# A change to a kernel

A Trainium2 kernel in raw Bass. Each change is traced through the code before it is run; then its result is given, and at the end why.

## The inputs

From the reference program:

~~~python
D_MODEL = 1024
BATCH = 1
SEQ = 256
DEPTH = 2
HEAD_DIM = 64
A_HEADS = 8
B_HEADS = 8
M_HEADS = 4
M_HEAD_DIM = 128
BRANCH_WIDTH = 512
N_BRANCH = 3
MOBA_BLOCK = 256
MOBA_TOPK = 3
IDX_HEADS = 8
IDX_DIM = 64
IDX_TOPK_MAX = 256
N_MEM = 256
ROPE_THETA = 500000.0
ROT_FRACTION = 4
Q_BLOCK = 128
RMS_EPS = 1e-6
IN_WIDTHS = (
    BRANCH_WIDTH, BRANCH_WIDTH, BRANCH_WIDTH, BRANCH_WIDTH,
    BRANCH_WIDTH, BRANCH_WIDTH, BRANCH_WIDTH, BRANCH_WIDTH,
    IDX_HEADS * IDX_DIM, IDX_DIM, IDX_HEADS,
    BRANCH_WIDTH, BRANCH_WIDTH,
    N_BRANCH * D_MODEL,
)
IN_COLS = sum(IN_WIDTHS)
GLA_HEADS = 4
GLA_WIDTH = GLA_HEADS * HEAD_DIM
GLA_GATE_RANK = 16
GLA_TAU = 16.0
GLA_CHUNK = 64
RWKV_HEADS = 4
RWKV_WIDTH = RWKV_HEADS * HEAD_DIM
RWKV_DECAY_RANK = 64
RWKV_ICLR_RANK = 64
RWKV_VRES_RANK = 32
RWKV_GATE_RANK = 160
RWKV_GN_EPS = 64e-5
NSA_HEADS = 8
NSA_KV_HEADS = 2
NSA_WIDTH = NSA_HEADS * HEAD_DIM
NSA_KV_WIDTH = NSA_KV_HEADS * HEAD_DIM
NSA_CMP_BLOCK = 32
def setup_inputs(seed=0):
    out = dict(first_inputs(seed))
    for name, value in second_inputs(seed + 1).items():
        if name != "x":
            out[name + "_2"] = value
    return out
def setup_inputs(seed=0):
    import zlib
    import numpy as np
    out = dict(_drawn_inputs(seed))
    spreads = {}
    factors = {'norm_g': 3.803,
     'mem_norm_g': 8.0,
     'final_g': 2.699,
     'gla_w_a2_2': 3.524,
     'gla_b_a_2': 8.0,
     'gla_ln_w_2': 7.358,
     'gla_ln_b_2': 8.0,
     'rwkv_mu_vres_2': 3.957,
     'rwkv_w2_2': 8.0,
     'rwkv_a0_2': 8.0,
     'rwkv_v0_2': 8.0,
     'rwkv_k_k_2': 40.163,
     'rwkv_k_a_2': 6.683,
     'rwkv_ln_w_2': 8.0,
     'rwkv_ln_b_2': 33.752,
     'nsa_pos_k_2': 64.0,
     'nsa_pos_v_2': 47.053}
    for name, (base, spread) in spreads.items():
        noise = np.random.default_rng([zlib.crc32(name.encode()), seed]).standard_normal(out[name].shape)
        drawn = base * np.exp(spread * noise) if base else spread * noise
        out[name] = jnp.asarray(drawn.astype(out[name].dtype))
    for name, factor in factors.items():
        out[name] = (out[name] * factor).astype(out[name].dtype)
    return out
~~~

## The kernel

This version passes the check below. Parts that the changes do not touch are left out, as marked.

~~~python
from contextlib import ExitStack
import numpy as np
import concourse.bass as bass
from concourse import mybir
P = 128
F32 = mybir.dt.float32
F32R = mybir.dt.float32r
ALU = mybir.AluOpType
ACT = mybir.ActivationFunctionType
AX_X = mybir.AxisListType.X
D = 1024
S = 256
NT = S // P
KC = D // P
DEPTH = 2
HALF = 512
BR = 512
HD = 64
# ... lines 19 to 22 left out
AQ, AK, AV, AG, BQ, BK, BV, BG, IQ = [BR * i for i in range(9)]
# ... lines 24 to 31 left out
SPLIT = 4
class Count:
    def __init__(self, ctx, nc, name):
        self.sem = ctx.enter_context(nc.semaphore(name))
# ... lines 36 to 38 left out
    def at(self, k):
        return self.sem, self.base + k
# ... lines 41 to 55 left out
    def done(self, ins, signal=None):
        c = signal or self.chain
        ins.then_inc(c.sem, 1)
        c.n += 1
        self.open[c] = c.n
    def settle(self):
        for c, n in self.open.items():
            self.eng.wait_ge(c.sem, n)
        self.open = {}
class Weights:
    def __init__(self, ctx, nc, chip):
        self.nc, self.chip = nc, chip
# ... lines 68 to 74 left out
    def add(self, layer, steps, sums, plain=()):
# ... lines 76 to 89 left out
    def begin(self, s):
        return self.first[self.layer, s]
# ... lines 92 to 164 left out
class Banks:
# ... lines 166 to 174 left out
    def at(self, use, layer=None):
        return self.index[self.layer if layer is None else layer, use]
    def fill(self, pe, use):
        self.index.setdefault((self.layer, use), self.filled.n)
        i, n = self.at(use), len(self.aps)
        assert self.filled.n == i, (use, i, self.filled.n)
        if i >= n:
            pe.wait_ge(self.emptied[i % n].sem, i // n)
        return self.aps[i % n]
# ... lines 184 to 189 left out
    def full(self, ins):
        ins.then_inc(self.filled.sem, 1)
        self.filled.n += 1
    def wait_filled(self, eng, use, layer=None):
        eng.wait_ge(self.filled.sem, self.at(use, layer) + 1)
    def read(self, eng, use, layer=None):
        self.wait_filled(eng, use, layer)
        return self.aps[self.at(use, layer) % len(self.aps)]
    def taken(self, eng, use):
        i, n = self.at(use), len(self.aps)
        eng.wait_ge(self.emptied[i % n].sem, i // n + 1)
    def drained(self, eng, use, layer=None):
        i, n = self.at(use, layer), len(self.aps)
        for k in range(max(0, i - n + 1), i + 1):
            eng.wait_ge(self.emptied[k % n].sem, k // n + 1)
    def empty(self, lane, ins, use, layer=None):
        i, n = self.at(use, layer), len(self.aps)
        c = self.emptied[i % n]
        c.n = i // n
        lane.done(ins, c)
# ... lines 210 to 224 left out
        self.ctx, self.nc, self.offset = ctx, nc, {}
# ... lines 226 to 230 left out
class Chip:
# ... lines 232 to 242 left out
        self.ps = ctx.enter_context(nc.psum_tensor("ps", [P, 8, HALF], F32))
    def bank(self, i):
        return self.ps[:, i, :]
# ... lines 246 to 268 left out
    PJ.add(l, [(s, t) for s in STEPS1 for t in range(NT)])
# ... lines 270 to 291 left out
def first_layers(ctx, nc, chip, A, W, PJ, TP, layers=DEPTH):
    with ExitStack() as place:
        sb = Places(place, nc)
        H = sb("H", [P, NT, IN1])
# ... lines 296 to 330 left out
        chip.xg = xg
# ... lines 332 to 336 left out
        chip.xg_ok = xg_ok
# ... lines 338 to 353 left out
        def turned(b, n=2):
            return b[:, 0:n * S].rearrange("p (c t) -> p c t", c=n)
        for l in range(layers):
# ... lines 357 to 360 left out
            if True:
# ... lines 362 to 386 left out
                def _(pe):
# ... lines 388 to 407 left out
                    def step(s):
                        for n in range(W.end(s) - W.begin(s) + 1):
                            step_part(s, n)
# ... lines 411 to 483 left out
                    for k in range(max(len(LATE_PARTS), len(GROUPS1) + 2)):
# ... lines 485 to 496 left out
                        if k == len(IDX):
                            TP.drained(pe, ("q", 1, 1))
# ... lines 499 to 505 left out
                    TP.drained(pe, ("y", 5))
# ... lines 507 to 510 left out
                    def m_parts(i):
                        return lambda: pe.wait_ge(*m_hi.at(i + 1)), lambda: TP.taken(pe, ("m", i))
# ... lines 513 to 527 left out
                def _(act):
# ... lines 529 to 545 left out
                    def token_factor():
                        if l == 0:
                            act.wait_ge(x_in.sem, 16)
                        else:
                            PJ.drained(act, (("out", 1), NT - 1), l - 1)
# ... lines 551 to 555 left out
                    def take(s, t):
                        b = PJ.read(act, (s, t))
                        if s[0] == "in":
                            c0, w = COLS1[s[1]]
                            act.wait_ge(*h_rs.at(1))
                            PJ.empty(lane, nc.scalar.activation(H[:, t, c0:c0 + w], b[:, 0:w],
                                                                ACT.Sigmoid if s in TAIL_STEPS else ACT.Copy,
                                                                scale=st[:, 0, t:t + 1]), (s, t))
                        else:
                            act.wait_ge(mem_rs.sem, 1)
                            PJ.empty(lane, nc.scalar.activation(KV[:, t, s[1] * HALF:(s[1] + 1) * HALF], b[:, 0:HALF], ACT.Copy,
                                                                scale=mst[:, 0, t:t + 1]), (s, t))
# ... lines 568 to 572 left out
                    for s in [("mem", 0), ("mem", 1)] + [("in", j) for j in EARLY]:
                        for n in range(KC // 2):
# ... lines 575 to 578 left out
                            if s == ("in", EARLY[0]) and n == KC // 2 - 1:
                                TP.drained(act, ("h", 3))
                            pace(s, n)
                    for k in range(max(len(LATE_PARTS), len(GROUPS1) + 2)):
# ... lines 583 to 607 left out
                        if k < len(IDX):
# ... lines 609 to 611 left out
                            lane.done(nc.scalar.activation(sm[:, k % 2], scb, ACT.Relu,
                                                           scale=float(HD) ** -0.5), sc_read)
# ... lines 614 to 633 left out
                    for j, n in ((0, 2), (0, 3), (1, 0), (1, 1)):
                        pace(("out", j), n)
                        if (j, n) == (0, 2) and not last_layer:
                            act.wait_ge(*m_ok.at(2 * NT))
                            for k in range(KC):
                                lane.done(nc.scalar.activation(mn_hi[:, k, :], chip.memT[:, k, :], ACT.Copy,
                                                               scale=gv[:, l + 1, KC + k:KC + k + 1]), mn_hi_ok)
                @block.vector
                def _(dve):
# ... lines 643 to 687 left out
                    def rope(c0, nh):
                        X = H[:, :, c0:c0 + nh * HD].rearrange("p t (h d) -> p t h d", d=HD)
# ... lines 690 to 713 left out
                    PJ.drained(dve, (("in", 9), 1))
# ... lines 715 to 719 left out
                    for j, c0 in ((4, None), (5, BQ), (0, None), (1, AQ)):
# ... lines 721 to 723 left out
                        if c0 is not None:
                            PJ.drained(dve, (("in", j), 1))
# ... lines 726 to 801 left out
                    PJ.drained(dve, (("in", LATE[-1]), 1))
# ... lines 803 to 843 left out
GLR, GQ, GK, GV, GG = 1088, 1104, 1360, 1616, 1872
NKC, NKS, NKW, NQ, NVC, NVS, NVW, NGT = 2128, 2256, 2384, 2512, 3024, 3152, 3280, 3408
# ... lines 846 to 855 left out
CH = 64
LEVELS = 6
M_STRICT, M_INCL, M_EYE, M_BELOW = 6, 7, 8, 9
# ... lines 859 to 863 left out
SUMS2 = [(k, t, g) for k in range(2) for t in range(NT) for g in range(2)]
G2 = len(GROUPS2)
# ... lines 866 to 872 left out
    PJ.add(L, [(s, t) for s in STEPS2 if s[0] in ("gt", "up", "dn") or s[0] == "in" and s[1] not in (4, 5) for t in range(NT)])
# ... lines 874 to 899 left out
def second_layers(ctx, nc, chip, A, out, W, PJ, TP, NB_, CB, units_banks, ST, OB, layers=DEPTH):
    with ExitStack() as place:
        sb = Places(place, nc)
        x, xT, masks = chip.x, chip.xT, chip.masks
        H = sb("H2", [P, NT, IN2])
        H_lo = sb.over("H2_low", "H2", [P, NT, IN2])
        OT = xT
        arena = sb("arena", [P, 10240])
        FT = sb("FT", [P, len(WIN), S])
        LD = sb("LD", [P, 4, S])
        CUM = sb("CUM", [P, 4, S])
        EP = sb("EP", [P, 4, S])
# ... lines 912 to 933 left out
        KPt = H[:, :, NQ:NQ + HALF]
        VT = H[:, :, NKC:NKC + S]
        Us = H[:, :, GG:GG + S]
        Y = H[:, :, GQ:GQ + HALF]
        PTf = LD[:, 0:2, :]
        Wb, Qb = (EE[:, n:n + 2, :].rearrange("p c (u d) -> p (c u) d", d=CH) for n in (0, 2))
        SP = [sb("SP", [P, 4, P]), LD[:, 2:4, :].rearrange("p a (b n) -> p (a b) n", b=2)]
# ... lines 941 to 959 left out
        PN = carve("rec", [2, 2, S])
        RB, RK = carve("rec", [8, P]), carve("rec", [8, P])
        qT = carve("rec", [4, S])
        KT = carve("rec", [2, S])
        TT, T_, LA, AK = (carve("rec", [8, P]) for _ in range(4))
# ... lines 965 to 969 left out
        ln = carve("ffn", [4, D])
        sg = EE.rearrange("p (t c) s -> p t (c s)", t=2)
        scb, ptb, ob = chip.bank(4), chip.bank(5), chip.bank(0)
        ev, before = {}, {}
        def E(name):
            if name not in ev:
                ev[name] = Count(ctx, nc, "e_" + name)
            return ev[name]
# ... lines 978 to 980 left out
        def turned(b, n=2):
            return b[:, 0:n * S].rearrange("p (c t) -> p c t", c=n)
# ... lines 983 to 987 left out
        def last_of(s):
            return max(a for a in range(G2) if GROUPS2[a][:3] == s)
        def half(u, par):
            return u[:, 4 * par:4 * par + 4, :]
        for l in range(layers):
          L = DEPTH + l
          ctx.next_layer()
          XB = units_banks[l]
          for u in (PJ, TP, NB_, CB, XB, ST, OB, W):
              u.layer = L
          spare = [nc.alloc_sbuf_tensor_at(f"spare{l}_{n}", [P, 4 * HALF], F32,
                                           offset=chip.parts_at + 4 * 4 * HALF * ((W.kth[W.begin(("out_nsa", 0))] + n) % SPLIT))
                   for n in range(SPLIT)]
          VV = spare[1][:, 0:1024].rearrange("p (u n) -> p u n", u=8)
          gl = [spare[1][0:2 * NC, 1024 + 512 * n:1536 + 512 * n] for n in range(2)]
          pc = spare[2][:, 0:256].rearrange("p (t h n) -> p t h n", t=NT, h=8)
# ... lines 1004 to 1014 left out
          if True:
# ... lines 1016 to 1039 left out
            def _(pe):
# ... lines 1041 to 1063 left out
                def first_product(n, t):
                    W.multiply(pe, ("in", 0), n, by_feature(xT), by_feature(x_lo), [t], parts_in=(
                        lambda: pe.wait_ge(*E("x_high").at(2 * t + n // 2 + 1)), lambda: TP.taken(pe, ("x", t, n // 2))))
# ... lines 1067 to 1069 left out
                def small(use, w, rhs, nk=1):
# ... lines 1071 to 1073 left out
                            ins = pe.matmul(b[:, c * S:(c + 1) * S], sw[:, w + k, c * P:(c + 1) * P], rhs[k], start=(k == 0), stop=(k == nk - 1))
                    TP.full(ins)
                def head_sums(use, ready):
                    b = TP.fill(pe, (use,))
                    pe.wait_ge(*E(ready).at(2))
                    TP.full(pe.matmul(b[:, :], chip.ones[:], TM2.rearrange("p c s -> p (c s)"), start=True, stop=True))
                def units(use, par, X, R):
                    b = XB.fill(pe, (use, par))
                    r = slice(64 * par, 64 * par + 64)
                    for n in range(4):
                        c, t = n // 2, n % 2
                        ins = pe.matmul(b[:, n, :], X[r, c, t * P:(t + 1) * P], R[r, c, t * P:(t + 1) * P], start=True, stop=True)
                    XB.full(ins)
                def in_step_1(n):
                    if n == 1:
                        PJ.drained(pe, (("in", 0), 1))
                        turn_f(0)
                    if n == 3:
                        turn_f(1)
                def in_step_2(n):
                    if n == 1:
                        PJ.drained(pe, (("in", 1), 1))
# ... lines 1096 to 1098 left out
                def in_step_3(n):
                    if n == 1:
                        PJ.drained(pe, (("in", 2), 1))
# ... lines 1102 to 1112 left out
                def in_step_4(n):
                    if n == 1:
                        PJ.drained(pe, (("in", 3), 1))
# ... lines 1116 to 1134 left out
                def in_step_6(n):
# ... lines 1136 to 1142 left out
                    if n == 3:
                        NB_.drained(pe, (("in", 5), 1))
# ... lines 1145 to 1147 left out
                def compress(kv, i):
                    item = W.begin(("cmp", kv)) + i // 4
                    if i == 0:
                        if kv == 0:
                            CB.fill(pe, (("cmp", 1)))
                            PJ.drained(pe, (("in", 6), 1))
# ... lines 1154 to 1177 left out
                def scores(a):
# ... lines 1179 to 1183 left out
                    else:
                        NB_.drained(pe, (("in", 5), 1))
# ... lines 1186 to 1201 left out
                def values(a):
# ... lines 1203 to 1206 left out
                    if a == 0:
                        CB.drained(pe, ("cmp", 1))
                    elif q == 0:
                        pe.wait_ge(*E("o_read").at(s))
# ... lines 1211 to 1217 left out
                def block_scores():
                    pe.wait_ge(*E("sc_read").at(G2))
# ... lines 1220 to 1225 left out
                def block_turn_p():
                    pe.wait_ge(*E("pc_exp").at(1))
                    pe.wait_ge(*E("pt").at(G2))
# ... lines 1229 to 1231 left out
                def block_values(t):
                    pe.wait_ge(*E("o_read").at(len(SUMS2) + t))
                    if t == 0:
                        pe.wait_ge(*E("pt").at(G2 + 1))
                        TP.taken(pe, ("kvc",))
                    ins = pe.matmul(ob[:, :], PTc[:, t, :], vblk.rearrange("p h d -> p (h d)"), start=True, stop=True)
                    ins.then_inc(*E("o_full").up())
                def nsa(a):
                    if a < G2:
                        scores(a)
                    if 0 <= a - 1 < G2:
                        turn_p(a - 1)
                    if 0 <= a - 2 < G2:
                        values(a - 2)
                def gla(n):
                    for par in range(2):
                        if par == 0 and n:
                            pe.wait_ge(*E("pn").at(n))
                        units(("g", n), par, *((FT[:, F_GK:F_GK + 2, :], FT[:, F_GQ:F_GQ + 2, :]) if n == 0 else
                                               (PN[:, (n - 1) % 2], PN[:, (n - 1) % 2])))
                def four(use, par, X, R):
                    b = XB.fill(pe, (use, par))
                    for u in range(4):
                        ins = pe.matmul(b[:, u, :], X[:, 4 * par + u, :], R[:, 4 * par + u, :], start=True, stop=True)
                    XB.full(ins)
                def turn_four(use, par, X):
                    b = XB.fill(pe, (use, par))
# ... lines 1259 to 1261 left out
                def turn_back(n):
                    for par in range(2):
                        XB.taken(pe, (("X", n - 1), par))
                        turn_four(("T", n), par, TT)
                def across(n):
                    for par in range(2):
                        four(("V", n), par, LA, TT)
                def inverse(n):
                    for par in range(2):
                        XB.taken(pe, (("V", n), par))
                        XB.taken(pe, (("T", n), par))
                        four(("X", n), par, T_, VV)
                def turn_kept(t):
                    if t == 0:
                        pe.wait_ge(*E("kp").at(1))
# ... lines 1277 to 1288 left out
                def out_nsa(n):
                    TP.taken(pe, ("n", 1))
                    W.multiply(pe, ("out_nsa", n // 2), n % 2, by_feature(OT), by_feature(x_lo))
                def outputs(t):
# ... lines 1293 to 1303 left out
                def unknowns(i):
                    t = i // 2
                    ST.taken(pe, ("D", i - 1))
                    b = TP.fill(pe, ("U", i))
                    for c in range(2):
                        ins = pe.matmul(b[:, c * P:(c + 1) * P], PTf[:, c, t * P:(t + 1) * P], SP[i % 2][:, 2 + c, :], start=True, stop=True)
                    TP.full(ins)
                def increment(i):
# ... lines 1312 to 1324 left out
                def from_state(i):
                    t = i // 2
                    b = TP.fill(pe, ("I", i))
                    for c in range(4):
                        q = GQt[:, c] if c < 2 else FT[:, F_R + c - 2]
                        ins = pe.matmul(b[:, c * P:(c + 1) * P], q[:, t * P:(t + 1) * P], SP[i % 2][:, c, :], start=True, stop=True)
                    TP.full(ins)
# ... lines 1332 to 1343 left out
                nsa(0)
                PJ.drained(pe, (("in", 6), 1))
                turn_blocks("vc", 1)
# ... lines 1347 to 1388 stand in the diff
                TP.drained(pe, ("W",))
                for u in range(8):
                    ins = pe.matmul(b[:, u * CH:(u + 1) * CH], TT[:, u, :], Wb[:, u, :], start=True, stop=True)
                TP.full(ins)
                for par in range(2):
                    b = XB.fill(pe, ("P", par))
                    for n in range(4):
                        c, t = n // 2, n % 2
# ... lines 1397 to 1421 stand in the diff
                        t = n // 2
                        pe.wait_ge(*E("normed").at(t + 1))
                        turn(("y", t), [Y[:, t, c * P:(c + 1) * P] for c in range(4)])
                ST.drained(pe, ("Y", 1))
# ... lines 1426 to 1430 left out
                for t in range(NT):
# ... lines 1432 to 1434 left out
                    for n in range(KC // 2):
                        W.multiply(pe, ("gt", 0), n, by_feature(xT), by_feature(x1_lo), [t], parts_in=(
                            lambda: pe.wait_ge(*E("x1_high").at(2 * t + n // 2 + 1)), lambda: TP.taken(pe, ("x1", t, n // 2))))
                def turn_acts(j):
                    c0, w = FCOLS[j]
                    PJ.drained(pe, (("up", j), 1))
# ... lines 1441 to 1450 left out
                for j in range(2):
                    product(("dn", j), by_feature(aT), lambda k, t: H_lo[:, t, k * P:(k + 1) * P], apart=3 * j,
                            parts_in=lambda n: None if j or n < turned_before else (
                                lambda: pe.wait_ge(*E("a_high").at(n + 1)), lambda: TP.taken(pe, ("a", n))))
            @block.scalar
            def _(act):
# ... lines 1457 to 1472 left out
                if l == 0:
                    PJ.drained(act, (("out", 1), NT - 1), L - 1)
# ... lines 1475 to 1607 left out
                def nsa(a):
                    if 0 <= a - 1 < G2:
                        turned_p(a - 1)
                    if a < G2:
                        exps(a)
                def decayed(n):
                    act.wait_ge(*E("pd").at(n + 1))
                    lane.done(sc.activation(PN[:, n % 2], PN[:, n % 2], ACT.Exp, scale=1.0 / 16), E("pe"))
                def turned_back(n):
                    for par in range(2):
                        b = XB.read(act, (("T", n), par))
                        XB.empty(lane, sc.copy(half(T_, par), b), (("T", n), par))
                def across(n):
                    for par in range(2):
                        b = XB.read(act, (("V", n), par))
                        XB.empty(lane, sc.copy(half(VV, par), b), (("V", n), par))
                def kept(use, dst):
                    b = TP.read(act, use)
# ... lines 1626 to 1686 stand in the diff
                        ins = sc.activation(VAL[:, c, t * P:(t + 1) * P], b[:, c * P:(c + 1) * P], ACT.Identity,
                                            scale=vec[:, V_LNW + c:V_LNW + c + 1], bias=vec[:, V_LNB + c:V_LNB + c + 1])
                        lane.done(ins) if c < 3 else TP.empty(lane, ins, ("y", t))
                    W.high(act, W.begin(("out_mix", 1)) + t)
                for k in range(2):
# ... lines 1692 to 1710 left out
                    if k == 0:
# ... lines 1712 to 1717 left out
                        def sigmoids(j, tiles=range(NT)):
                            for t in tiles:
                                b = PJ.read(act, (("gt", j), t))
                                if j >= 1:
                                    PJ.drained(act, (("up", j - 1), t))
# ... lines 1723 to 1735 left out
            def _(dve):
# ... lines 1737 to 1770 left out
                def roped(j, t, c0, n, col, e):
# ... lines 1772 to 1777 left out
                    X, a_, b_ = by_head(b[:, c0:c0 + n]), by_head(ra[:, t, 0:n]), by_head(rb[:, t, 0:n])
# ... lines 1779 to 1866 left out
                def masked(use, dst, m):
                    for par in range(2):
                        b = XB.read(dve, (use, par))
                        XB.empty(lane, v.tensor_tensor(half(dst, par), b, mask4(m), ALU.mult), (use, par))
                def joined(n):
                    for par in range(2):
                        b = XB.read(dve, (("X", n), par))
                        lane.settle()
                        XB.empty(lane, v.copy_predicated(half(TT, par), mask4(n).bitcast(mybir.dt.int32), b), (("X", n), par))
# ... lines 1876 to 1887 left out
                def output(s):
                    kind, t, g = SUMS2[s]
                    dve.wait_ge(*E("o_full").at(last_of(SUMS2[s]) + 1))
                    dve.wait_ge(*E("p").at(last_of(SUMS2[s]) + 1))
# ... lines 1892 to 1900 left out
                def nsa(a):
                    if a < G2:
                        soft(a)
                    if 0 <= a - 2 < G2 and last_of(GROUPS2[a - 2][:3]) == a - 2:
                        output(SUMS2.index(GROUPS2[a - 2][:3]))
# ... lines 1906 to 1912 left out
                def gelu_out():
                    dve.wait_ge(*E("ge_sig").at(1))
                    tt(gl[1], gl[1], gl[0], ALU.mult, E("gelu"))
# ... lines 1916 to 1933 left out
                def block_soft():
                    dve.wait_ge(*E("sc_full").at(G2 + 1))
                    for t in range(NT):
                        stt(pc[:, t], scb[:, t * P:(t + 1) * P].rearrange("p (h n) -> p h n", h=8), 0.125,
                            chip.cmpb[:, t, :].unsqueeze(1).to_broadcast([P, 8, NB]), ALU.mult, ALU.add, E("sc_read") if t else None, settle=False)
                    lane.settle()
                    lane.done(v.tensor_reduce(nmc[:, :, :], pc, AX_X, ALU.max))
                    tt(pc, pc, nmc[:, :, :].unsqueeze(3).to_broadcast([P, NT, 8, NB]), ALU.subtract, E("mxc"))
# ... lines 1942 to 1951 left out
                def block_output(t):
                    dve.wait_ge(*E("o_full").at(G2 + t + 1))
# ... lines 1954 to 1960 left out
                def parts(n):
                    return [level(n, u) for u in (PN[:, n % 2], CUM[:, 0:2, :], FT[:, F_GQ:F_GQ + 2, :], FT[:, F_GK:F_GK + 2, :])]
                def decays(n):
                    w = 1 << n
                    pn, cu, _, _ = parts(n)
                    mid = cu[:, :, 0, w - 1:w].to_broadcast([P, S // w, w])
                    if n >= 2:
                        XB.wait_filled(dve, (("g", n - 1), 1))
                    tt(pn[:, :, 0, :], mid, cu[:, :, 0, :], ALU.subtract)
                    tt(pn[:, :, 1, :], cu[:, :, 1, :], mid, ALU.subtract, E("pd"), settle=False)
                def gla(n):
                    if n < LEVELS:
                        pn, _, q_, k_ = parts(n)
                        dve.wait_ge(*E("pe").at(n + 1))
                        tt(pn[:, :, 0, :], pn[:, :, 0, :], k_[:, :, 0, :], ALU.mult)
                        tt(pn[:, :, 1, :], pn[:, :, 1, :], q_[:, :, 1, :], ALU.mult, E("pn"), settle=False)
                    if n + 1 < LEVELS:
                        decays(n + 1)
                    lane.settle()
                    for par in range(2):
                        b = XB.read(dve, (("g", n), par))
                        if n == 0:
                            ins = v.tensor_tensor(half(SC, par), b, mask4(M_EYE), ALU.mult)
# ... lines 1984 to 1990 stand in the diff
                    else:
                        TP.taken(dve, ("mv",))
# ... lines 1993 to 1998 stand in the diff
                blocks(0, "kc")
                tt(Kf, Kn, EN[:, :, :], ALU.mult, E("k_tilde"))
                masked("BA", LA, M_BELOW)
# ... lines 2002 to 2044 stand in the diff
                    yv = Y[:, t, :].rearrange("p (h d) -> p h d", d=HD)
                    sv = CUM[:, 2 * t:2 * t + 2, :].rearrange("p m (h d) -> p (m h) d", d=HD)
                    mean, var, sd = (st[:, n, 8 * t:8 * t + 8] for n in (0, 1, 2))
                    return yv, sv, mean, var, sd
                def centre(t):
                    b = ST.read(dve, ("Y", t))
                    TP.taken(dve, ("I", 2 * t + 1))
                    lane.settle()
                    ST.empty(lane, v.tensor_tensor(Y[:, t, :], b[:, :], Y[:, t, :], ALU.add), ("Y", t))
                    yv, _, mean, _, _ = norm(t)
                    lane.settle()
# ... lines 2056 to 2062 stand in the diff
                    lane.done(v.tensor_reduce(var, sv, AX_X, ALU.add))
# ... lines 2064 to 2069 stand in the diff
                    tt(yv, yv, inv.unsqueeze(2).to_broadcast([P, 8, HD]), ALU.mult, E("normed"))
                def mixed(t):
                    n = slice(t * P, (t + 1) * P)
                    TP.taken(dve, ("y", t))
# ... lines 2074 to 2077 left out
                    lane.done(v.tensor_copy(OT[:, 0:4, n], VAL[:, :, n]))
                    tt(x_lo[:, 0:4, n], VAL[:, :, n], OT[:, 0:4, n], ALU.subtract, E("mixed"))
                def step(i):
                    t, r = i // 2, slice(64 * (i % 2), 64 * (i % 2) + 64)
                    TP.taken(dve, ("Q",))
# ... lines 2083 to 2116 stand in the diff
                def residual(banks, s, j, t, L=L):
                    b = banks.read(dve, ((s, j), t), L)
                    xs = x[:, t, j * HALF:(j + 1) * HALF]
                    banks.empty(lane, v.scalar_tensor_tensor(out=xs, in0=xs, scalar=ALPHA, in1=b[:, :],
# ... lines 2121 to 2123 left out
                def layer_norm(k, t, l=l):
# ... lines 2125 to 2127 left out
                    dve.wait_ge(E("ln_in").sem, 64 * (l + 1))
# ... lines 2129 to 2182 left out
def layout(inputs):
# ... lines 2184 to 2190 left out
    def rope(theta, half):
        inv = np.float32(theta) ** (-np.arange(half, dtype=np.float32) / np.float32(half))
# ... lines 2193 to 2197 left out
    def at(v, size, off):
        out = np.zeros((DEPTH, size), np.float32)
        out[:, off:off + v.shape[1]] = v
        return out
# ... lines 2202 to 2221 left out
    gla, nsa = w[:, :, :1040], np.split(w[:, :, 2096:], [512, 640, 768, 896, 1024, 1152, 1280], axis=2)
# ... lines 2223 to 2242 left out
def build(nc, A, out, first=DEPTH, second=DEPTH):
    with Scope() as ctx:
        chip = Chip(ctx, nc)
        W = Weights(ctx, nc, chip)
        PJ = Banks(ctx, nc, "pj", [chip.bank(0), chip.bank(1)])
        TP = Banks(ctx, nc, "tp", [chip.bank(2), chip.bank(3)])
        NB_ = Banks(ctx, nc, "nb", [chip.bank(4 + i) for i in range(4)])
        CB = Banks(ctx, nc, "cb", [chip.bank(0)])
        XB = [Banks(ctx, nc, f"xb{l}", [chip.bank(i).rearrange("p (u n) -> p u n", u=4) for i in (6, 7, 1)]) for l in range(second)]
        ST = Banks(ctx, nc, "st", [chip.bank(1)])
        OB = Banks(ctx, nc, "ob", [chip.bank(4 + i) for i in range(4)])
        for l in range(first):
            first_plan(A, W, PJ, TP, l)
        for l in range(second):
            second_plan(A, W, PJ, NB_, CB, OB, first + l, l)
        W.low(nc.gpsimd)
        chip.consts_in = Count(ctx, nc, "consts2_in")
        with ExitStack() as c1:
# ... lines 2261 to 2267 left out
            def load_consts(sp):
                for n, t in chip.const.items():
                    sp.dma_start(t[:], A[n]).then_inc(chip.consts_in.sem, 16)
# ... lines 2271 to 2273 left out
        chip.vfirst = ctx.enter_context(nc.sbuf_tensor("vfirst", [P, 2, S], F32))
        chip.rope2, chip.cmpb, chip.ones, chip.masks, chip.reset, chip.rowv, chip.own = (
            chip.const[n] for n in ("rope2", "cmpb", "ones", "masks", "reset", "rowv", "own"))
        second_layers(ctx, nc, chip, A, out, W, PJ, TP, NB_, CB, XB, ST, OB, second)
def kernel(**inputs):
# ... lines 2279 to 2282 left out
    A = {n: nc.dram_tensor("in_" + n, a.shape, F32, kind="ExternalInput").ap() for n, a in arrays.items()}
# ... lines 2284 to 2287 left out
~~~

## The check

Each version is built for the chip and then run in the instruction-level simulator with its race detector on. The run must end, and the outputs must be finite and agree with the reference within bounds. A version can fail by a data race, a semaphore race, a deadlock, NaN or inf, wrong values, a read of memory that it has not written, or a refusal by the build. The simulator fills memory that was never written with NaN and refuses most reads of bytes that still belong to an earlier tile.

## Change 1, to the kernel above

~~~diff
--- before.py
+++ after.py
@@ -1347,42 +1347,54 @@
                 pe.wait_ge(*E("k_tilde").at(1))
                 units("AK", 0, Kf, KK)
                 units("AK", 1, Kf, KK)
-                for i in range(16):
+                for i in range(8):
                     compress(0, i)
-                nsa(1)
                 for par in range(2):
                     XB.taken(pe, ("BA", par))
                     turn_four(("X", 0), par, LA)
+                for i in range(8, 16):
+                    compress(0, i)
+                turn_back(1)
+                across(1)
+                for i in range(8):
+                    compress(1, i)
+                inverse(1)
+                for i in range(8, 16):
+                    compress(1, i)
+                turn_back(2)
+                across(2)
                 pe.wait_ge(*E("r_tilde").at(1))
                 units("RB", 0, BP, Rf)
                 units("RB", 1, BP, Rf)
-                for i in range(16):
-                    compress(1, i)
-                turn_back(1)
+                inverse(2)
                 gla(0)
+                nsa(1)
+                turn_back(3)
+                across(3)
                 turn_kept(0)
                 turn_kept(1)
+                inverse(3)
                 gla(1)
+                nsa(2)
+                turn_back(4)
+                across(4)
                 turn_ends(0)
                 turn_ends(1)
-                nsa(2)
+                inverse(4)
                 units("RK", 0, Kf, Rf)
                 units("RK", 1, Kf, Rf)
                 head_sums("bn", "rkr")
                 pe.wait_ge(*E("v_mixed").at(1))
                 turn(("vt",), [FT[:, F_V + c, t * P:(t + 1) * P] for t in range(NT) for c in range(2)])
+                nsa(3)
+                turn_back(5)
+                across(5)
                 compressed()
-                nsa(3)
                 first_guess()
+                inverse(5)
                 compressed_kv()
-                for n in range(1, LEVELS):
-                    across(n)
-                    nsa(2 + 2 * n)
-                    inverse(n)
-                    gla(n + 1)
-                    nsa(3 + 2 * n)
-                    if n + 1 < LEVELS:
-                        turn_back(n + 1)
+                gla(2)
+                nsa(4)
                 for par in range(2):
                     XB.taken(pe, (("X", LEVELS - 1), par))
                 b = TP.fill(pe, ("Q",))
@@ -1397,25 +1409,37 @@
                         ins = pe.matmul(b[:, n, :], BAt[:, t, 256 + c * P:256 + (c + 1) * P], TT[:, 4 * par + n, :],
                                         start=True, stop=True)
                     XB.full(ins)
+                nsa(5)
+                increment(0)
+                gla(3)
+                XB.taken(pe, ("P", 0))
+                XB.taken(pe, ("P", 1))
+                for i in range(1, 3):
+                    unknowns(i)
+                    increment(i)
+                    nsa(5 + i)
+                    from_state(i)
+                    gla(3 + i)
+                unknowns(3)
+                nsa(8)
+                from_state(3)
+                gla(6)
+                nsa(9)
+                for par in range(2):
+                    XB.taken(pe, (("g", LEVELS), par))
+                outputs(0)
+                nsa(10)
+                outputs(1)
+                nsa(11)
                 block_scores()
-                XB.drained(pe, ("P", 1))
+                nsa(12)
                 block_turn_p()
-                increment(0)
-                block_values(0)
-                unknowns(1)
-                increment(1)
-                from_state(1)
-                block_values(1)
-                unknowns(2)
-                increment(2)
-                from_state(2)
-                outputs(0)
-                unknowns(3)
+                nsa(13)
+                for t in range(NT):
+                    block_values(t)
                 pe.wait_ge(*E("ns").at(NT))
                 turn(("n", 0), [NS[:, t, c * P:(c + 1) * P] for c in range(2) for t in range(NT)])
-                from_state(3)
                 turn(("n", 1), [NS[:, t, c * P:(c + 1) * P] for c in range(2, 4) for t in range(NT)])
-                outputs(1)
                 for n in range(4):
                     out_nsa(n)
                     if n % 2:
@@ -1626,61 +1650,72 @@
                     TP.empty(lane, sc.copy(dst, b[:, :]), use)
                 nsa(0)
                 decayed(0)
-                nsa(1)
                 turned_back(1)
-                kept(("kp", 0), KPt[:, 0])
-                kept(("kp", 1), KPt[:, 1])
+                across(1)
+                turned_back(2)
+                across(2)
                 act.wait_ge(*E("ge_in").at(1))
                 lane.done(sc.activation(gl[0], gl[0], ACT.Sigmoid, scale=2.0 * 0.7978845608028654), E("ge_sig"))
                 decayed(1)
+                nsa(1)
+                turned_back(3)
+                across(3)
+                kept(("kp", 0), KPt[:, 0])
+                kept(("kp", 1), KPt[:, 1])
+                decayed(2)
+                nsa(2)
+                turned_back(4)
+                across(4)
                 kept(("ba", 0), BAt[:, 0])
                 kept(("ba", 1), BAt[:, 1])
-                nsa(2)
                 b = TP.read(act, ("vt",))
                 TP.empty(lane, sc.copy(VT, both(b)), ("vt",))
                 nsa(3)
+                turned_back(5)
+                across(5)
                 kept(("W",), Wb.rearrange("p u d -> p (u d)"))
-                for n in range(1, LEVELS):
-                    across(n)
-                    if n + 1 < LEVELS:
-                        decayed(n + 1)
-                    nsa(2 + 2 * n)
-                    nsa(3 + 2 * n)
-                    if n + 1 < LEVELS:
-                        turned_back(n + 1)
+                decayed(3)
+                nsa(4)
                 kept(("Q",), Qb.rearrange("p u d -> p (u d)"))
                 for par in range(2):
                     r = slice(64 * par, 64 * par + 64)
                     b = XB.read(act, ("P", par))
                     XB.empty(lane, sc.copy(PTf[r, :, :].rearrange("p c s -> p (c s)"), b[r, :, :].rearrange("p u n -> p (u n)")), ("P", par))
+                for k, n in enumerate(("ln1_w_2", "ln1_b_2", "ln2_w_2", "ln2_b_2")):
+                    act.dma_start(ln[:, k, :], A[n][l].partition_broadcast(P)).then_inc(E("ln_in").sem, 16)
+                nsa(5)
+                def state_decay(i):
+                    ST.taken(act, ("D", i - 1))
+                    for c in (2, 3, 0, 1):
+                        lane.done(sc.activation(SP[(i + 1) % 2][:, c, :], SP[i % 2][:, c, :], ACT.Copy,
+                                                scale=EP[:, c, i * CH + CH - 1:i * CH + CH]), E("decayed") if c == 1 else None)
+                def between(i):
+                    r = slice(64 * (i % 2), 64 * (i % 2) + 64)
+                    b = TP.read(act, ("I", i))
+                    TP.empty(lane, sc.copy(Y[r, i // 2, :], b[r, :]), ("I", i))
+                for i in range(1, 3):
+                    state_decay(i)
+                    decayed(3 + i)
+                    nsa(5 + i)
+                    between(i)
+                nsa(8)
+                between(3)
+                for a in range(9, G2 + 1):
+                    nsa(a)
                 act.wait_ge(*E("mxc").at(1))
                 lane.done(sc.activation(spare[2][:, 0:256], spare[2][:, 0:256], ACT.Exp), E("pc_exp"))
-                for k, n in enumerate(("ln1_w_2", "ln1_b_2", "ln2_w_2", "ln2_b_2")):
-                    act.dma_start(ln[:, k, :], A[n][l].partition_broadcast(P)).then_inc(E("ln_in").sem, 16)
                 act.wait_ge(*E("pt_full").at(G2 + 1))
                 lane.done(sc.copy(spare[2][:, 256:512], ptb[:, 0:S]), E("pt"))
-                for i in range(1, 4):
-                    r = slice(64 * (i % 2), 64 * (i % 2) + 64)
-                    if i < 3:
-                        ST.taken(act, ("D", i - 1))
-                        for c in (2, 3, 0, 1):
-                            lane.done(sc.activation(SP[(i + 1) % 2][:, c, :], SP[i % 2][:, c, :], ACT.Copy,
-                                                    scale=EP[:, c, i * CH + CH - 1:i * CH + CH]), E("decayed") if c == 1 else None)
-                    if i == 3:
-                        b = TP.read(act, ("n", 0))
-                        lane.done(sc.copy(OT[:, 4:6, :], turned(b)), E("n_high"))
-                    b = TP.read(act, ("I", i))
-                    TP.empty(lane, sc.copy(Y[r, i // 2, :], b[r, :]), ("I", i))
-                    if i == 2:
-                        act.wait_ge(*E("o_read").at(len(SUMS2) + NT))
-                        W.high(act, W.begin(("out_nsa", 0)) + 1)
-                b = TP.read(act, ("n", 1))
-                lane.done(sc.copy(OT[:, 6:8, :], turned(b)), E("n_high"))
-                W.high(act, W.begin(("out_nsa", 0)) + SPLIT - 1)
                 for t in range(NT):
                     act.wait_ge(*E("var").at(t + 1))
                     eight = slice(8 * t, 8 * t + 8)
                     lane.done(sc.activation(st[:, 2, eight], st[:, 1, eight], ACT.Sqrt), E("sd"))
+                act.wait_ge(*E("o_read").at(len(SUMS2) + NT))
+                W.high(act, W.begin(("out_nsa", 0)) + 1)
+                for i in range(2):
+                    b = TP.read(act, ("n", i))
+                    lane.done(sc.copy(OT[:, 4 + 2 * i:6 + 2 * i, :], turned(b)), E("n_high"))
+                W.high(act, W.begin(("out_nsa", 0)) + SPLIT - 1)
                 for t in range(NT):
                     b = TP.read(act, ("y", t))
                     for c in range(4):
@@ -1984,7 +2019,7 @@
                         else:
                             ins = v.copy_predicated(half(SC, par), mask4(n - 1).bitcast(mybir.dt.int32), b)
                         XB.empty(lane, ins, (("g", n), par))
-                def mix_values():
+                def values_mixed():
                     Vf = chip.vfirst[:, :, :]
                     if l == 0:
                         lane.done(v.tensor_copy(Vf, Vn), E("v_mixed"))
@@ -1993,6 +2028,7 @@
                         tt(Vf, Vf, Vn, ALU.subtract)
                         tt(Vf, Vf, BON[:, :, :], ALU.mult)
                         tt(Vn, Vn, Vf, ALU.add, E("v_mixed"))
+                def bonus():
                     b = TP.read(dve, ("bn",))
                     lane.settle()
                     TP.empty(lane, v.tensor_tensor(BON[:, :, :], both(b), Vn, ALU.mult), ("bn",))
@@ -2002,43 +2038,44 @@
                 PJ.wait_filled(dve, (("in", 6), 1))
                 nsa(0)
                 blocks(1, "vc")
+                masked("AK", AK, M_STRICT)
+                dve.wait_ge(*E("eye").at(1))
+                joined(0)
+                decays(0)
                 for c in range(2):
                     stt(TM2[:, c, :], FT[:, F_R + c, :], vec[:, V_RK + c:V_RK + c + 1], FT[:, F_K + c, :], ALU.mult, ALU.mult,
                         E("rkr"), settle=False)
                 tt(Rn, Rn, EP[:, 2:4, :], ALU.mult, E("r_tilde"))
-                masked("AK", AK, M_STRICT)
-                decays(0)
-                nsa(1)
+                joined(1)
                 dve.wait_ge(*E("exps").at(5))
                 tt(KP[:, 0:2, :], FT[:, F_GK:F_GK + 2, :], EE[:, 0:2, :], ALU.mult)
                 tt(GQt[:, :, :], FT[:, F_GQ:F_GQ + 2, :], EP[:, 0:2, :], ALU.mult, settle=False)
                 tt(BB[:, :, :], BB[:, :, :], EE[:, 2:4, :], ALU.mult, settle=False)
                 tt(Kn, Kn, EE[:, 2:4, :], ALU.mult, E("kp"))
-                dve.wait_ge(*E("eye").at(1))
-                joined(0)
-                masked("RB", RB, M_INCL)
                 lane.done(v.memset(HIDk, 0.0))
                 lane.done(v.memset(HIDv.rearrange("p f b m -> p (f b m)"), 0.0))
                 lane.done(v.memset(kblk, 0.0))
                 gelu_in()
+                masked("RB", RB, M_INCL)
+                joined(2)
                 gla(0)
+                nsa(1)
+                gelu_out()
+                joined(3)
                 gla(1)
-                gelu_out()
-                mix_values()
                 nsa(2)
+                values_mixed()
+                joined(4)
                 masked("RK", RK, M_INCL)
+                bonus()
+                nsa(3)
                 compressed()
-                nsa(3)
+                joined(5)
                 compressed_kv()
-                for n in range(1, LEVELS):
-                    nsa(2 + 2 * n)
-                    joined(n)
-                    gla(n + 1)
-                    nsa(3 + 2 * n)
-                block_soft()
+                gla(2)
+                nsa(4)
                 dve.wait_ge(*E("gg_sig").at(1))
                 tt(FT[:, F_GG:F_GG + 2, :], FT[:, F_GG:F_GG + 2, :], TM, ALU.mult)
-                lane.settle()
                 lane.done(v.memset(SP[1][:, :, :], 0.0))
                 lane.done(v.memset(Y[0:64, 0, :], 0.0))
                 def norm(t):
@@ -2056,7 +2093,7 @@
                     lane.done(v.tensor_reduce(mean, yv, AX_X, ALU.add))
                     ts(mean, mean, 1.0 / HD, None, ALU.mult)
                     tt(yv, yv, mean.unsqueeze(2).to_broadcast([P, 8, HD]), ALU.subtract)
-                def scale(t):
+                def spread(t):
                     yv, sv, inv, var, sd = norm(t)
                     tt(sv, yv, yv, ALU.mult)
                     lane.settle()
@@ -2064,6 +2101,8 @@
                     for m, eps in ((0, LN_EPS), (1, RWKV_GN_EPS)):
                         ts(var[:, 4 * m:4 * m + 4], var[:, 4 * m:4 * m + 4], 1.0 / HD, eps, ALU.mult, ALU.add,
                            E("var") if m else None, settle=m == 0)
+                def scale(t):
+                    yv, sv, inv, var, sd = norm(t)
                     dve.wait_ge(*E("sd").at(t + 1))
                     lane.settle()
                     lane.done(v.reciprocal(inv, sd))
@@ -2083,34 +2122,51 @@
                     q_ = Qb.rearrange("p (a c t) d -> p c a t d", a=2, c=2)[r, :, :, t, :]
                     us = Us[r, t, :].rearrange("p (c a d) -> p c a d", c=2, a=2)
                     if i == 0:
+                        lane.settle()
                         lane.done(v.tensor_copy(us, q_), E("u0"))
                     else:
                         b = TP.read(dve, ("U", i))
                         lane.settle()
                         TP.empty(lane, v.tensor_tensor(us, b[r, 0:256].rearrange("p (c a d) -> p c a d", c=2, a=2), q_, ALU.add), ("U", i))
-                    if i < 3:
-                        b = ST.read(dve, ("D", i)).rearrange("p (c n) -> p c n", c=4)
-                        new = SP[(i + 1) % 2]
-                        if i:
-                            dve.wait_ge(*E("decayed").at(i))
-                        lane.settle()
-                        for hf in range(2):
-                            h = slice(64 * hf, 64 * hf + 64)
-                            ins = (v.tensor_tensor(new[h, :, h], new[h, :, h], b[h, :, h], ALU.add) if i else
-                                   v.tensor_copy(new[h, :, h], b[h, :, h]))
-                            ST.empty(lane, ins, ("D", i)) if hf else lane.done(ins)
+                def grown(i):
+                    b = ST.read(dve, ("D", i)).rearrange("p (c n) -> p c n", c=4)
+                    new = SP[(i + 1) % 2]
+                    if i:
+                        dve.wait_ge(*E("decayed").at(i))
+                    lane.settle()
+                    for hf in range(2):
+                        h = slice(64 * hf, 64 * hf + 64)
+                        ins = (v.tensor_tensor(new[h, :, h], new[h, :, h], b[h, :, h], ALU.add) if i else
+                               v.tensor_copy(new[h, :, h], b[h, :, h]))
+                        ST.empty(lane, ins, ("D", i)) if hf else lane.done(ins)
                 step(0)
+                nsa(5)
+                grown(0)
+                gla(3)
+                for i in range(1, 3):
+                    step(i)
+                    grown(i)
+                    nsa(5 + i)
+                    gla(3 + i)
+                step(3)
+                nsa(8)
+                gla(6)
+                nsa(9)
+                centre(0)
+                nsa(10)
+                spread(0)
+                nsa(11)
+                block_soft()
+                centre(1)
+                nsa(12)
+                spread(1)
+                nsa(13)
                 block_sums()
-                step(1)
                 block_output(0)
-                step(2)
                 block_output(1)
-                step(3)
                 for i in range(2):
                     low(x_lo[:, 4 + 2 * i:6 + 2 * i, :], ("n", i), OT[:, 4 + 2 * i:6 + 2 * i, :], i, "n_high")
-                centre(0)
                 scale(0)
-                centre(1)
                 scale(1)
                 mixed(0)
                 mixed(1)
~~~

### Trace

1. Hunks in order.
   - PE, first half: the chain X0, T/V/X 1 to 5 is unrolled among `compress`, `units("RB")`, `gla(0)`, `gla(1)`, the `nsa` calls and `turn_kept`. Only XB, TP, CB and the nsa banks are touched.
   - PE, second half: `XB.drained(pe, ("P", 1))` is removed. `increment(0)` now stands after `nsa(5)`, `gla(3)` to `gla(6)` stand among the state steps, `XB.taken` is added for P and for g 6, and `nsa(5..13)` are spread out. XB and ST are both touched.
   - ACT: the same reordering. `state_decay` and `between` are split out, the `ln` DMA is moved up, and the `n` copies follow the square roots.
   - DVE: `mix_values` becomes `values_mixed` and `bonus`, `scale` becomes `spread` and `scale`, and `step` becomes `step` and `grown`. The `gla(3..6)` and `nsa(5..13)` calls are interleaved.

2. Do the fills and reads of X, T and V agree across engines? PE goes `turn_back(n)`, `across(n)`, `inverse(n)`. ACT goes `turned_back(n)`, `across(n)`. DVE goes `joined(n)`. `turn_back(n)` waits `XB.taken(("X", n-1))` and `inverse(n)` waits V n and T n. V n itself reads TT, which was already waited on at T n. T_ and VV may be rewritten at n+1 only after T n+1 is filled, and that needs X n taken, so the earlier product has finished. This chain holds.

3. Is `decayed(n)` placed consistently with DVE? ACT runs decayed 0, 1, 2, 3, then 4 and 5 in the loop as `decayed(3 + i)`. DVE raises `pd` n+1 inside `decays(n)`, which `gla(n-1)` calls. `decayed(3)` needs DVE `gla(2)`, and that waits `pe` 3, given by `decayed(2)`, placed earlier. `decayed(4)` needs `gla(3)`, which DVE runs after `grown(0)`. `grown(0)` needs D 0, whose PE fill comes after `nsa(5)` and the u0 event. ACT's `state_decay(1)` waits D 0 taken, then `decayed(4)` waits pd 5, and DVE `gla(3)` waits `pe` 4, given by `decayed(3)` before `nsa(4)`. No cycle shows here.

4. The new overlap is XB against ST, so the banks come next:
   `XB = [Banks(... for i in (6, 7, 1)]) ...]` and `ST = Banks(ctx, nc, "st", [chip.bank(1)])`.
   XB's third slot and ST's only slot are the same PSUM bank. The diff changes neither line. `fill` waits only
   `pe.wait_ge(self.emptied[i % n].sem, i // n)`, its own allocator's count, so nothing in `fill` orders XB against ST. Before the change, `XB.drained(pe, ("P", 1))` stood between the last XB fill and the first D, and no XB fill came afterwards. That wait is gone.

5. Which XB fills reach bank 1? If BA takes indices 0 and 1 and AK 2 and 3, the count runs:
   - X0 4,5; T1 6,7; V1 8,9; X1 10,11; T2 and V2 12 to 15; RB 16,17; X2 18,19
   - g0 20,21; T3 and V3 22 to 25; X3 26,27; g1 28,29; T4 and V4 30 to 33; X4 34,35
   - RK 36,37; T5 38,39; V5 40,41; X5 42,43; g2 44,45; P 46,47
   - g3 48,49; g4 50,51; g5 52,53; g6 54,55

   Remainder 2 is bank 1, which from P on gives P par 1 (47), g4 par 0 (50) and g5 par 1 (53). The start of BA lies in lines left out, but g3, g4 and g5 are six consecutive fills. Any offset puts exactly two of them in bank 1.

6. Trip i = 1 on PE: `unknowns(1)`, `increment(1)`, `nsa(6)`, `from_state(1)`, `gla(4)`. `increment(1)` produces D 1, which DVE reads with `b = ST.read(dve, ("D", i))`, so it lies in bank 1. The wait that this read is over is `ST.taken(pe, ("D", i - 1))` in `unknowns(2)`, one trip later, after `gla(4)`.

   Does something else hold `gla(4)` back? Its printed waits are `pe.wait_ge(*E("pn").at(n))`, here 4, and the XB slot count. `pn` 4 is raised in DVE `gla(3)`, before DVE `step(1)` and `grown(1)`. Slot 2 needs only P par 1 emptied, by ACT. DVE's `grown(1)` comes after both.

7. Does `nsa(6)` order it by accident? PE does `scores(6)`, `turn_p(5)`, `values(4)`. The DVE softmax of group 5 is in DVE `nsa(5)`, before `grown(0)`; group 6 is in DVE `nsa(6)`, after `grown(1)`, and turning it belongs to PE `nsa(7)`. `from_state(1)` prints only a TP fill and reads SP[1], finished by `grown(0)`. Parts of `scores` and `values` are left out, but none of their printed producers is later than `grown(1)`. So g4's matmul may write bank 1 while DVE still reads D 1.

8. The other offsets. g3 comes after `increment(0)` and before `unknowns(1)` waits D 0, and its `pn` 3 comes from DVE `gla(2)`. g5 comes after `increment(2)` and before `unknowns(3)` waits D 2, with `pn` 5 raised in `gla(4)`, ahead of `grown(2)`. Every one of the six fills sits inside an open D window, so no offset escapes. g6 follows `unknowns(3)`, and its taken waits stand before `outputs(0)`; that pair is ordered.

9. The removed wait bites in a second place. By the count above P par 1 is in bank 1 and is read by ACT's `sc.copy(PTf...)`. PE goes to `nsa(5)` and `increment(0)` before `XB.taken(pe, ("P", 1))`. PE `nsa(5)` waits only for work on groups up to 4, and ACT's `nsa(4)` stands before its P copies. The u0 event comes from DVE after Q is taken, and ACT copies Q before P. Neither proves the P copy done, though the body of `increment` is left out.

10. Is a write beside a read of that bank harmless if the columns differ? D spans four 128-column blocks and a g fill spans all four u blocks, on all partitions, so the bytes are the same. The Trainium skill's PSUM page also makes any two engines in one bank and quadrant at once a collision that the hardware does not arbitrate, so engines must be held apart by bank.

11. Remaining places. `spread` and `scale` keep the `var` and `sd` order. ACT's square roots wait `var` 2 from DVE `spread(1)`, before `block_sums`. `bonus` follows `values_mixed` and reads Vn through `lane.settle()`. The `ln` DMA now starts after the P copies, while `carve("ffn")` and `carve("rec")` may share arena bytes. RB, RK or TT could overlap `ln`, but the offsets are left out, so this stays open.

12. Weighing: the XB and ST overlap in bank 1 is fixed by printed lines for every index offset, with no semaphore between the g fill and DVE's read of D. Should timing leave the values intact, a race detector still meets the unordered pair. Wrong values would be only a consequence, and no deadlock was found. The forecast is a data race on PSUM bank 1, first at `increment(0)` against the P copy or at the first g fill that falls in the bank.

Verdict before the run: it fails with a data race (chance of passing: 4 in 100).

### Result

The version failed with a data race.

~~~text
PsumBankConflict: PSUM bank conflict (core 0): Activation READ(ps) and the earlier PE WRITE(ps) both use PSUM bank 1, partitions 64-95, and nothing orders them: the earlier instruction is PE instruction #3751 and engine Activation is only synchronized with PE instructions through #3740.
Prior Instruction I-8275 :  PE Matmult out=[dt.float32@ps_set+512:[[4096, 128], [1, 128]]] in=[dt.float32@H2_set+1616:[[6864, 64], [1, 128]], dt.float32@H2_set+2512:[[6864, 64], [1, 128]]] start_tensor_calc=True stop_tensor_calc=False tile_size=(64, 128) tile_position=(0, 0) 
Current Instruction I-10050 : ACT TensorCopy wait:S[xb0_filled]>=48 out=[dt.float32@LD_set+65536:[[1024, 64], [1, 512]]] in=[dt.float32@ps_set+262656:[[4096, 64], [1, 512]]]  update:S[xb0_emptied2]++1
~~~

## Trying a fix

Step 9 found this pair: `increment(0)` is the earlier PE write in bank 1, and ACT's P par 1 copy, waiting `xb0_filled` >= 48, is the read. Steps 4 to 8 show the same overlap for g3 to g5. XB must leave ST's bank; one `taken` wait would cover only P.

~~~diff
--- before.py
+++ after.py
@@ -2305,5 +2305,5 @@
         NB_ = Banks(ctx, nc, "nb", [chip.bank(4 + i) for i in range(4)])
         CB = Banks(ctx, nc, "cb", [chip.bank(0)])
-        XB = [Banks(ctx, nc, f"xb{l}", [chip.bank(i).rearrange("p (u n) -> p u n", u=4) for i in (6, 7, 1)]) for l in range(second)]
+        XB = [Banks(ctx, nc, f"xb{l}", [chip.bank(i).rearrange("p (u n) -> p u n", u=4) for i in (6, 7)]) for l in range(second)]
         ST = Banks(ctx, nc, "st", [chip.bank(1)])
         OB = Banks(ctx, nc, "ob", [chip.bank(4 + i) for i in range(4)])
~~~

P and every g fill now stay in banks 6 and 7, so D alone holds bank 1. Each XB fill waits for the fill two places earlier, which is stricter; the printed pairs are emptied in fill order before PE's next pair, so no cycle shows. The left-out BA fill and the earlier `ln` DMA over arena bytes remain risks, the second being a race that this one could have hidden. Chance of passing: 68 in 100.

The patched version passed the check.

The pass bears out the cure of the reported pair. By the printed slots the overlap of the g fills with D is gone too, though no run had reported it. The patched version was not run on a chip. All XB fills, the early ones too, lose a third slot, which is more order than P and the later g fills need. "XB must leave ST's bank" is too strong: a drain before `increment(0)` would protect P, and waits both ways between D and the two g fills in bank 1 could order those. "g3 to g5" should be g4 par 0 and g5 par 1. "D alone holds bank 1" omits Y and PJ.

## Why change 1 failed

The deciding rule is in the message and in the Trainium skill's PSUM page: two engines on one bank and quadrant must be ordered. `fill` counts only its own ring, so XB and ST needed a wait between them. In the passing kernel `XB.drained(pe, ("P", 1))` before the first D gave it. A chip would be harmed: D 0 can overwrite P before the copy, or the accesses collide.

The trace in hindsight. The forecast was right. Step 9 decided it, on the removed drain; `xb0_filled>=48` confirms step 5's count of P par 1 as index 47 and bank 1, whose start had rested on left-out lines.

Step 9 left the body of `increment` open; the message settles that no sufficient wait stood there. Step 7 rested partly on left-out parts of `scores` and `values`.

Steps 6 to 8 led with g fills against D, a second fault that this message does not name and that no run tested by itself. The patched version lacks it, since no XB fill reaches bank 1. Step 11's doubt about `ln` is not raised by the passing run.

To carry over. When a reordering moves the fills of two bank rings, or the waits between them, list the physical banks of both rings. At each place where a shared bank passes from one ring to the other, check that the next write is ordered, directly or through other waits, after the last access by the other ring.
